# A change to a kernel

A Trainium2 kernel in Tile for eight cores. Each change is traced through the code before it is run; then its result is given, and at the end why.

## The reference

~~~python
import jax, jax.numpy as jnp
from jax import lax
import numpy as np
D_MODEL = 1024
BATCH = 1
SEQ = 1024
DEPTH = 2
P_DIM = 256
N_MIXERS = 2
CONV_WIDTH = 3
M_HEADS = 4
QK_HEAD = D_MODEL // 2 // M_HEADS
V_HEAD = D_MODEL // M_HEADS
QK_DIM = M_HEADS * QK_HEAD
V_DIM = M_HEADS * V_HEAD
MLSTM_IN = 2 * QK_DIM + 2 * V_DIM + 2 * M_HEADS
CHUNK = 64
D_FF = 2816
EPS = 1e-6
N_CONV_LAYERS = (DEPTH + 1) // 2
N_MLSTM_LAYERS = DEPTH // 2
kernel_name = "hybrid_shortconv_mlstm_convglu_sandwich"
def rms_norm(x, g):
    xf = x.astype(jnp.float32)
    y = xf * lax.rsqrt(jnp.mean(xf * xf, axis=-1, keepdims=True) + EPS)
    return (y * g.astype(jnp.float32)).astype(x.dtype)
def causal_dwconv(x, w):
    k = w.shape[0]
    return lax.conv_general_dilated(
        x, w.astype(x.dtype)[:, None, :], window_strides=(1,), padding=((k - 1, 0),),
        dimension_numbers=("NWC", "WIO", "NWC"), feature_group_count=x.shape[-1])
def short_conv_mixer(x, w_in, w_conv, w_out):
    b_gate, c_gate, u = jnp.split(x @ w_in, 3, axis=-1)
    return (b_gate * causal_dwconv(c_gate * u, w_conv)) @ w_out
def mlstm_chunk_step(carry, xs):
    c_state, n_state, m_state = carry
    q, k, v, ig, lf = xs
    b = jnp.cumsum(lf, axis=-1)
    causal = jnp.tril(jnp.ones((CHUNK, CHUNK), dtype=bool))
    log_d = jnp.where(causal, b[..., :, None] - b[..., None, :] + ig[..., None, :], -jnp.inf)
    log_inter = b + m_state[..., None]
    m_row = jnp.maximum(log_inter, jnp.max(log_d, axis=-1))
    w_intra = jnp.exp(log_d - m_row[..., None])
    w_inter = jnp.exp(log_inter - m_row)
    s = jnp.einsum("bhld,bhsd->bhls", q, k) * w_intra
    num = w_inter[..., None] * jnp.einsum("bhld,bhde->bhle", q, c_state) + jnp.einsum("bhls,bhse->bhle", s, v)
    den = w_inter * jnp.einsum("bhld,bhd->bhl", q, n_state) + jnp.sum(s, axis=-1)
    h = num / jnp.maximum(jnp.abs(den), jnp.exp(-m_row))[..., None]
    b_last = b[..., -1]
    log_a = b_last[..., None] - b + ig
    m_new = jnp.maximum(b_last + m_state, jnp.max(log_a, axis=-1))
    decay = jnp.exp(b_last + m_state - m_new)
    w_a = jnp.exp(log_a - m_new[..., None])
    c_new = decay[..., None, None] * c_state + jnp.einsum("bhs,bhsd,bhse->bhde", w_a, k, v)
    n_new = decay[..., None] * n_state + jnp.einsum("bhs,bhsd->bhd", w_a, k)
    return (c_new, n_new, m_new), h
def mlstm_mixer(x, w_in, gate_bias, head_norm, w_out):
    bsz, seq, _ = x.shape
    nc = seq // CHUNK
    q, k, v, o, ig, fg = jnp.split(
        x @ w_in, [QK_DIM, 2 * QK_DIM, 2 * QK_DIM + V_DIM, 2 * QK_DIM + 2 * V_DIM,
                   2 * QK_DIM + 2 * V_DIM + M_HEADS], axis=-1)
    gb = gate_bias.astype(jnp.float32)
    ig = ig.astype(jnp.float32) + gb[:M_HEADS]
    lf = jax.nn.log_sigmoid(fg.astype(jnp.float32) + gb[M_HEADS:])
    def to_chunks(t, dh):
        return t.astype(jnp.float32).reshape(bsz, nc, CHUNK, M_HEADS, dh).transpose(1, 0, 3, 2, 4)
    def gate_chunks(t):
        return t.reshape(bsz, nc, CHUNK, M_HEADS).transpose(1, 0, 3, 2)
    qc = to_chunks(q, QK_HEAD)
    kc = to_chunks(k, QK_HEAD) * (QK_HEAD ** -0.5)
    vc = to_chunks(v, V_HEAD)
    init = (jnp.zeros((bsz, M_HEADS, QK_HEAD, V_HEAD), jnp.float32),
            jnp.zeros((bsz, M_HEADS, QK_HEAD), jnp.float32),
            jnp.zeros((bsz, M_HEADS), jnp.float32))
    _, h = lax.scan(mlstm_chunk_step, init, (qc, kc, vc, gate_chunks(ig), gate_chunks(lf)))
    h = h.transpose(1, 0, 3, 2, 4).reshape(bsz, seq, M_HEADS, V_HEAD)
    h = h * lax.rsqrt(jnp.mean(h * h, axis=-1, keepdims=True) + EPS)
    h = (h.reshape(bsz, seq, V_DIM) * head_norm.astype(jnp.float32)).astype(x.dtype)
    return (h * jax.nn.sigmoid(o)) @ w_out
def conv_glu(x, w_up, w_conv, w_down):
    g, u = jnp.split(x @ w_up, 2, axis=-1)
    return (jax.nn.gelu(causal_dwconv(g, w_conv), approximate=True) * u) @ w_down
def setup_float32(seed: int = 0) -> dict:
    key = jax.random.key(0)
    ks = jax.random.split(key, 24)
    def nrm(k, shape, scale):
        return jax.random.normal(k, shape, jnp.float32) * scale
    def gain(k, shape):
        return 1.0 + 0.05 * jax.random.normal(k, shape, jnp.float32)
    forget_bias = jnp.linspace(3.0, 6.0, M_HEADS, dtype=jnp.float32)
    gate_bias = jnp.concatenate([
        nrm(ks[12], (N_MLSTM_LAYERS, M_HEADS), 0.1),
        forget_bias[None, :] + nrm(ks[13], (N_MLSTM_LAYERS, M_HEADS), 0.1)], axis=-1)
    return {
        "x": nrm(ks[0], (BATCH, SEQ, D_MODEL), 1.0),
        "p": nrm(ks[1], (DEPTH, BATCH, SEQ, P_DIM), 1.0),
        "norm_mix_pre": gain(ks[2], (DEPTH, D_MODEL)),
        "norm_mix_post": gain(ks[3], (DEPTH, D_MODEL)),
        "norm_ffn_pre": gain(ks[4], (DEPTH, D_MODEL)),
        "norm_ffn_post": gain(ks[5], (DEPTH, D_MODEL)),
        "sc_w_in": nrm(ks[6], (N_CONV_LAYERS, D_MODEL, 3 * D_MODEL), D_MODEL ** -0.5),
        "sc_w_conv": nrm(ks[7], (N_CONV_LAYERS, CONV_WIDTH, D_MODEL), CONV_WIDTH ** -0.5),
        "sc_w_out": nrm(ks[8], (N_CONV_LAYERS, D_MODEL, D_MODEL), D_MODEL ** -0.5),
        "ml_w_in": nrm(ks[9], (N_MLSTM_LAYERS, D_MODEL, MLSTM_IN), D_MODEL ** -0.5),
        "ml_gate_bias": gate_bias,
        "ml_head_norm": gain(ks[10], (N_MLSTM_LAYERS, V_DIM)),
        "ml_w_out": nrm(ks[11], (N_MLSTM_LAYERS, V_DIM, D_MODEL), V_DIM ** -0.5),
        "ffn_w_up": nrm(ks[14], (DEPTH, D_MODEL, 2 * D_FF), D_MODEL ** -0.5),
        "ffn_w_conv": nrm(ks[15], (DEPTH, CONV_WIDTH, D_FF), CONV_WIDTH ** -0.5),
        "ffn_w_down": nrm(ks[16], (DEPTH, D_FF, D_MODEL), D_FF ** -0.5),
        "ple_norm_gate": gain(ks[17], (DEPTH, D_MODEL)),
        "ple_w_gate": nrm(ks[18], (DEPTH, D_MODEL, D_MODEL), D_MODEL ** -0.5),
        "ple_w_proj": nrm(ks[19], (DEPTH, P_DIM, D_MODEL), P_DIM ** -0.5),
        "ple_norm_out": gain(ks[20], (DEPTH, D_MODEL)),
    }
def reference_float32(x, p, norm_mix_pre, norm_mix_post, norm_ffn_pre, norm_ffn_post,
              sc_w_in, sc_w_conv, sc_w_out, ml_w_in, ml_gate_bias, ml_head_norm, ml_w_out,
              ffn_w_up, ffn_w_conv, ffn_w_down, ple_norm_gate, ple_w_gate, ple_w_proj, ple_norm_out):
    for i in range(DEPTH):
        j = i // N_MIXERS
        h = rms_norm(x, norm_mix_pre[i])
        if i % N_MIXERS == 0:
            y = short_conv_mixer(h, sc_w_in[j], sc_w_conv[j], sc_w_out[j])
        else:
            y = mlstm_mixer(h, ml_w_in[j], ml_gate_bias[j], ml_head_norm[j], ml_w_out[j])
        x = x + rms_norm(y, norm_mix_post[i])
        y = conv_glu(rms_norm(x, norm_ffn_pre[i]), ffn_w_up[i], ffn_w_conv[i], ffn_w_down[i])
        x = x + rms_norm(y, norm_ffn_post[i])
        gate = jax.nn.sigmoid(rms_norm(x, ple_norm_gate[i]) @ ple_w_gate[i])
        x = x + rms_norm(gate * (p[i] @ ple_w_proj[i]), ple_norm_out[i])
    return x
_drawn_inputs = setup_float32
def setup_float32(seed=0):
    import zlib
    import numpy as np
    out = dict(_drawn_inputs(seed))
    spreads = {}
    factors = {'ple_norm_gate': 3.884}
    for name, (base, spread) in spreads.items():
        noise = np.random.default_rng([zlib.crc32(name.encode()), seed]).standard_normal(out[name].shape)
        drawn = base * np.exp(spread * noise) if base else spread * noise
        out[name] = __import__('jax').numpy.asarray(drawn.astype(out[name].dtype))
    for name, factor in factors.items():
        out[name] = (out[name] * factor).astype(out[name].dtype)
    return out
def setup_inputs():
    return {k: jnp.asarray(v).astype(jnp.bfloat16) for k, v in setup_float32(0).items()}
def reference(**inputs):
    out = reference_float32(**{k: v.astype(jnp.float32) for k, v in inputs.items()})
    return jax.tree.map(lambda v: v.astype(jnp.bfloat16), out)
~~~

## The kernel

This version passes the check below. Parts that the changes do not touch are left out, as marked.

~~~python
import numpy as np
import concourse.bass as bass
from concourse import masks, mybir
from concourse.libnrt import (
    PhysicalAddress,
    get_dma_mask_from_physical,
    logical_to_physical_core_id,
)
from concourse.kernels.custom_comms.operand import DstId, remote_transfer
BF = mybir.dt.bfloat16
F32 = mybir.dt.float32
I32 = mybir.dt.int32
# ... lines 13 to 16 left out
NT = 134
HALO = 6
W = NT // 2
BIG = -1.0e30
NCONST = 32
ENGINES = {mybir.EngineType.PE, mybir.EngineType.Activation, mybir.EngineType.DVE, mybir.EngineType.Pool}
XNS = 2000
def input_shard_spec():
    half = "hbm"
    return {
        "sc_w_conv": (None, None, half),
        "sc_w_out": (None, half, None),
        "ml_head_norm": (None, half),
        "ml_w_out": (None, half, None),
        "ffn_w_conv": (None, None, half),
# ... lines 32 to 48 left out
class Buf:
# ... lines 50 to 53 left out
    def __getitem__(self, key):
        if self.tile is None:
            self.tile = self.make()
        return self.tile[key]
# ... lines 58 to 63 left out
class Graph:
    LAT = {"PE": 150, "ACT": 130, "DVE": 140, "POOL": 130, "SP": 1800}
    def __init__(self):
        self.ops, self.writer, self.readers = [], {}, {}
        self.lead = 0
    TABLES = {"gelu": ("gelu",), "exp": ("exp",), "tanh": ("gelu", "exp"), "softplus": ("softplus",)}
    def op(self, eng, dur, fn, r=(), w=(), lat=None, tab=None):
        return self.any([(eng, dur, fn)], r, w, lat, tab)
    def any(self, choices, r=(), w=(), lat=None, tab=None):
        o = Op(choices, self.LAT[choices[0][0]] if lat is None else lat)
        o.tab = self.TABLES.get(tab)
        o.lead = self.lead
# ... lines 76 to 94 left out
    def order(self):
# ... lines 96 to 100 left out
        for o in self.ops:
            o.rank += o.lead
# ... lines 103 to 108 left out
        while ready:
            best = None
            for o, t in ready.items():
# ... lines 112 to 121 left out
                for eng, dur, fn in o.choices:
# ... lines 123 to 125 left out
                    key = (at // 60 if len(o.choices) == 1 else (at + dur // 4) // 60, -o.rank)
                    if best is None or key < best[0]:
                        best = (key, at, eng, dur, fn, o)
# ... lines 129 to 148 left out
        return sorted(done, key=lambda o: o.start)
    def emit(self, fill):
        end = None
        for o in self.order():
            if o.eng == "PE":
# ... lines 154 to 158 left out
class Kernel:
    def __init__(self, tc, ins, outs, sb, ps):
        self.tc, self.nc, self.ins, self.out = tc, tc.nc, ins, outs[0]
        self.sb, self.ps = sb, ps
        self.flip = 0
        self.loads = []
        self.spreads = {}
    def alt(self):
        self.flip ^= 1
        return self.flip
    def evac(self, out, in_, scale=None):
        if self.alt():
            self.nc.scalar.copy(out=out, in_=in_)
        else:
            self.nc.vector.tensor_copy(out=out, in_=in_)
    def up(self):
        return self.ps.tile([128, 512], F32, name="up", tag="up", bufs=4)
# ... lines 176 to 180 left out
    def pair(self, sends, sem):
        cc = self.cc
        for arm in self.arms():
            r = arm.logical % 8
            e = r % 2
            for to in (1 - e, e):
                d = self.core_of(arm, r - e + to)
                pa = PhysicalAddress.from_phys(d)
                dst, src = sends(e, to)
                cc.remote_dma(
                    dst, src, remote_sem=sem, pid=pa.pnc, routing_id=pa.rid,
# ... lines 192 to 206 left out
        sb = self.sb
# ... lines 208 to 214 left out
    def constants(self):
        nc, sb = self.nc, self.sb
        self.ident = sb.tile([128, 128], BF, name="ident")
        masks.make_identity(nc, self.ident[:])
        self.ident32 = sb.tile([2, 2], F32, name="ident32")
        nc.vector.tensor_copy(out=self.ident32[:], in_=self.ident[0:2, 0:2])
        self.ones_d = sb.tile([128, 128], BF, name="ones_d")
        nc.vector.memset(self.ones_d[:], 1.0 / 1024)
        self.ones_z = sb.tile([128, 128], BF, name="ones_z")
        nc.vector.memset(self.ones_z[:], 1.0 / 4096)
        hi = float(np.frombuffer((np.frombuffer(np.float32(EPS).tobytes(), np.uint32) & 0xFFFF0000).tobytes(), np.float32)[0])
        self.eps_hi = sb.tile([1, 256], BF, name="eps_hi")
        self.eps_lo = sb.tile([1, 256], BF, name="eps_lo")
        for t, v in ((self.eps_hi, hi), (self.eps_lo, EPS - hi)):
            nc.vector.memset(t[:, 0:128], v)
            nc.vector.memset(t[:, 128:256], 1.0)
        self.zeros = sb.tile([128, 512], BF, name="zeros")
        nc.gpsimd.memset(self.zeros[:], 0.0)
        self.ones2 = sb.tile([2, 128], F32, name="ones2")
        nc.vector.memset(self.ones2[:], 1.0)
        self.selneg = sb.tile([2, 2, 128], F32, name="selneg")
        for h in range(2):
            nc.vector.tensor_scalar(
                out=self.selneg[:, h, :], in0=self.ones2[:], scalar1=self.ident32[:, h : h + 1],
                scalar2=-1.0, op0=OP.mult, op1=OP.mult)
        self.negmask = sb.tile([128, 128], BF, name="negmask")
        nc.gpsimd.memset(self.negmask[:], 0.0)
        nc.gpsimd.affine_select(
            out=self.negmask[:], in_=self.negmask[:], pattern=[[1, 128]],
            compare_op=OP.is_ge, fill=BIG, base=0, channel_multiplier=-1)
    def load_small(self):
        nc, sb, ins = self.nc, self.sb, self.ins
        sync = nc.sync
# ... lines 248 to 253 stand in the diff
        halo = nc.s_assert_within(
            sync.snap(p * 256 - ((p + 3) // 4) * 6), 0, 762,
            skip_runtime_bounds_check_because="p is 0 to 3: 0, 250, 506 or 762")
        idx = sync.snap(p * 256 + e * W)
        first = nc.s_assert_within(
            sync.snap(idx - ((idx + 1023) // 1024) * HALO), 0, 829,
            skip_runtime_bounds_check_because="0 on rank 0, else p * 256 + e * 67 - 6")
        xt = self.xt = sb.tile([W, 2, 1024], BF, name="xt", tag="xt")
# ... lines 262 to 268 stand in the diff
        table = nc.inline_tensor(core_constants(), name="core_numbers")
        act = nc.scalar
        apid = act.partition_id()
        self.cn = sb.tile([128, NCONST], F32, name="cn")
        act.dma_start(out=self.cn[:], in_=table[bass.ds(apid, 1), :, :].rearrange("o p c -> (o p) c"))
# ... lines 274 to 312 stand in the diff
        for n, name in enumerate(self.norms):
            for l in range(2):
                i = (n * 2 + l) * 8
                self.gain[name, l] = cols[:, i : i + 8]
        for l in range(2):
# ... lines 318 to 328 stand in the diff
            g.op("DVE", dur, fn, r=[tp], w=["gains"])
    def load_p(self):
        nc, sb, g, sync, pp = self.nc, self.sb, self.g, self.nc.sync, self.ins["p"]
        pt = self.buf([128, 2, 2, 256], BF, "pt", "pt", 1)
# ... lines 333 to 340 stand in the diff
                self.turn_p(l, s, pt, ph)
    def turn_p(self, l, s, pt, ph):
        nc, g = self.nc, self.g
        t = self.pT[l, s] = self.sb.tile([128, 2, NT], BF, name=f"pT{l}{s}")
        tp = self.pbuf([128, 2, NT], BF, "tp", "up", 4)
        def flip():
            for k in range(2):
                nc.tensor.transpose(tp[:, k, HALO:NT], pt[:, l, s, k * 128 : (k + 1) * 128], self.ident[:])
                if s == 0:
                    nc.tensor.transpose(tp[:, k, 0:HALO], ph[:, l, k * 128 : (k + 1) * 128], self.ident[0:6, 0:6])
        g.op("PE", 300, flip, r=[(pt, l), ph], w=[tp])
        self.copy(256, lambda: t[:, :, HALO:NT], lambda: tp[:, :, HALO:NT], [tp], [("pT", l, s, 1)])
        if s == 0:
            g.op("DVE", 90, lambda: nc.vector.tensor_scalar(
                out=t[:, :, 0:HALO], in0=tp[:, :, 0:HALO], scalar1=self.cn[:, 0:1], scalar2=None, op0=OP.mult), r=[tp], w=[("pT", l, s, 0)])
        else:
            g.op("DVE", 90, lambda: nc.vector.tensor_copy(out=t[:, :, 0:HALO], in_=self.pT[l, 0][:, :, 128:NT]), r=[("pT", l, 0, 1)], w=[("pT", l, s, 0)])
    def load_x(self):
        nc, sb, g = self.nc, self.sb, self.g
        self.x = [sb.tile([128, 8, W], BF, name=f"x{s}") for s in range(2)]
        for s in self.leading(0, 1):
            tp = self.pbuf([128, 8, 72], BF, "tp", "up", 4)
            x = self.x[s]
            def flip(s=s, tp=tp):
                for k in range(8):
                    nc.tensor.transpose(tp[:, k, 0:W], self.xt[:, s, k * 128 : (k + 1) * 128], self.ident[0:W, 0:W])
            g.op("PE", 500, flip, r=[("xt", s)], w=[tp])
            g.op("DVE", 340, lambda tp=tp, x=x: nc.vector.tensor_copy(out=x[:], in_=tp[:, :, 0:W]), r=[tp], w=[("x", s)])
            if s == 0:
                g.op("DVE", 100, lambda x=x: nc.vector.tensor_scalar(
                    out=x[:, :, 0:HALO], in0=x[:, :, 0:HALO], scalar1=self.cn[:, 1:2], scalar2=None, op0=OP.mult), r=[("x", s)], w=[("x", s)])
    AHEAD = 6
    def load(self, out, in_):
        d = self.nc.sync.dma_start(out=out, in_=in_)
        if len(self.loads) >= self.AHEAD:
            self.tc.add_manual_dep(
                d.ins, self.loads[-self.AHEAD].ins.name,
                mybir.DependencyInfo(mybir.DependencyClass.Sync, mybir.DependencyReason.DATA), reason="pace")
        self.loads.append(d)
    def load_in(self, w, segs, tag):
        total = sum(n for _, n in segs)
        t = self.buf([128, 8, total], BF, "w_" + tag, "w_" + tag, 1)
        def go():
            at = 0
            for start, n in segs:
                src = w[:, bass.ds(start, n)].rearrange("(k p) c -> p k c", p=128)
                kk = max(1, min(8, 512 // n))
                for k in range(0, 8, kk):
# ... lines 389 to 395 stand in the diff
        e = self.e
        self.wsc = [
            self.load_in(w, [(e * 512 + (1024 * seg + 256 * j), 256) for seg in range(3)], f"in{j}") for j in range(2)
        ]
    def load_out(self, w, nk, tag):
        res = []
        for i in range(2):
            t = self.buf([128, nk, 512], BF, f"w_{tag}{i}", f"w_{tag}{i}", 1)
            def go(i=i, t=t):
                src = w[:, i * 512 : i * 512 + 512].rearrange("(k p) c -> p k c", p=128)
                for k in range(nk):
                    self.load(t[:, k], src[:, k])
            self.g.op("SP", nk * 400, go, w=[t])
            res.append(t)
        return res
    GROUPS = ((0, 3), (3, 3), (6, 3), (9, 2))
    def load_up(self, l):
        w = self.ins["ffn_w_up"][l]
        e = self.e
        self.wup = []
        for g, (c0, n) in enumerate(self.GROUPS):
            self.wup.append(self.load_in(
                w, [(e * 1408 + (c0 * 128 + 2816 * gu), n * 128) for gu in range(2)], f"up{g}"))
    def load_ple(self, l):
        wg, wp = self.ins["ple_w_gate"][l], self.ins["ple_w_proj"][l]
        gate = self.wgate = self.buf([128, 8, 512], BF, "w_gate", "w_gate", 1)
        proj = self.wproj = self.buf([128, 2, 512], BF, "w_proj", "w_proj", 1)
        def go():
            for k in range(8):
                self.load(gate[:, k], wg[k * 128 : k * 128 + 128, :])
        self.g.op("SP", 3200, go, w=[gate])
        self.g.op("SP", 800, lambda: self.load(proj[:], wp.rearrange("(k p) c -> p k c", p=128)), w=[proj])
    def load_ml(self):
        w = self.ins["ml_w_in"][0]
# ... lines 430 to 435 left out
    def pbuf(self, shape, dtype, name, tag, bufs):
        return Buf(self.ps, shape, dtype, name, tag, bufs)
    def upbuf(self):
        return self.pbuf([128, 512], F32, "up", "up", 4)
    def spread(self, key):
        if key not in self.spreads:
            name, _ = key
            t = self.buf([128, 8, W], BF, "g_" + name, "g_" + name, 1)
            self.g.op("POOL", 600, lambda: self.nc.gpsimd.tensor_copy(
                out=t[:], in_=self.gain[key].unsqueeze(2).to_broadcast([128, 8, W])), r=["gains_0" if name == "norm_mix_pre" else "gains"], w=[t])
            self.spreads[key] = t
        return self.spreads[key]
# ... lines 448 to 457 left out
    def warm(self, n):
        t = self.ps.tile([128, 512], F32, name="warm", tag="warm", bufs=1)
        for _ in range(n):
            self.nc.tensor.matmul(t[:], lhsT=self.ident[:], rhs=self.zeros[:], start=True, stop=True)
    def inv_rms(self, sq, ones, name):
        nc, g = self.nc, self.g
        ms = self.pbuf([128, 256], F32, "ms", "ms", 1)
# ... lines 465 to 469 left out
        g.op("PE", 330, mm, r=[(sq, 0), (sq, 1)], w=[ms])
# ... lines 471 to 479 left out
    def squares(self, src, key):
        nc, g = self.nc, self.g
        sq = self.buf([128, 8, W], BF, "sq", "sq", 2)
        for i in range(2):
            a = slice(i * 4, i * 4 + 4)
            act = lambda a=a: nc.scalar.activation(out=sq[:, a], in_=src()[:, a], func=AF.Square)
            dve = lambda a=a: nc.vector.tensor_tensor(out=sq[:, a], in0=src()[:, a], in1=src()[:, a], op=OP.mult)
            g.any([("ACT", 320, act), ("DVE", 210, dve)], r=[key], w=[(sq, i)])
# ... lines 488 to 495 left out
        g.any([("DVE", 350, lambda: nc.vector.tensor_tensor(out=xg[:], in0=x[:], in1=gn[:], op=OP.mult)),
               ("POOL", 1150, lambda: nc.gpsimd.tensor_tensor(out=xg[:], in0=x[:], in1=gn[:], op=OP.mult))], r=[("x", s), gn], w=[xg])
        r = self.inv_rms(sq, self.ones_d, "rpre")
        g.op("DVE", 350, lambda: nc.vector.tensor_tensor(out=xg[:], in0=xg[:], in1=self.bcast(r), op=OP.mult), r=[xg, r], w=[xg])
        g.op("POOL", 350, lambda: self.gather_send(s, xg), r=[xg], w=[("h", s)], lat=self.XLAT)
    XLAT = 2200
    def post(self, s, gain, summed):
# ... lines 503 to 505 left out
        src, key = (lambda: rs[:, 0]), ("rs", s)
        if not summed:
            ys = self.buf([128, 8, W], BF, "ys", "ys", 2)
            g.op("DVE", 350, lambda: nc.vector.tensor_tensor(out=ys[:], in0=rs[:, 0], in1=rs[:, 1], op=OP.add), r=[("rs", s)], w=[ys])
            src, key = (lambda: ys[:]), ys
        sq = self.squares(src, key)
        yg = self.buf([128, 8, W], BF, "yg", "yg", 2)
        g.any([("DVE", 350, lambda: nc.vector.tensor_tensor(out=yg[:], in0=src(), in1=gn[:], op=OP.mult)),
               ("POOL", 1150, lambda: nc.gpsimd.tensor_tensor(out=yg[:], in0=src(), in1=gn[:], op=OP.mult))], r=[key, gn], w=[yg])
        r = self.inv_rms(sq, self.ones_z if summed else self.ones_d, "rpost")
        g.op("DVE", 350, lambda: nc.vector.tensor_tensor(out=yg[:], in0=yg[:], in1=self.bcast(r), op=OP.mult), r=[yg, r], w=[yg])
        g.op("DVE", 350, lambda: nc.vector.tensor_tensor(out=x[:], in0=x[:], in1=yg[:], op=OP.add), r=[yg, ("x", s)], w=[("x", s)])
    def down(self, s, w, act, nk, at, keys=None):
        nc, g = self.nc, self.g
        part = self.buf([128, 2, 8, W], BF, "part", "part", 2)
        keys = keys or [(act, k) for k in range(nk)]
        for m in range(8):
            y = self.pbuf([128, NT], F32, "y", "y", 2)
            def mm(m=m, y=y):
                for k in range(nk):
                    nc.tensor.matmul(
                        y[:], lhsT=w[m // 4][:, k, (m % 4) * 128 : (m % 4 + 1) * 128],
                        rhs=act[:, k, at : at + NT], start=(k == 0), stop=(k == nk - 1))
            g.op("PE", 69 * nk, mm, r=[w[m // 4]] + keys, w=[y])
            out = lambda m=m: part[:, :, m]
            src = lambda y=y: y[:].rearrange("p (e t) -> p e t", e=2)
            g.any([("ACT", 165, lambda o=out, i=src: nc.scalar.copy(out=o(), in_=i())),
                   ("DVE", 205, lambda o=out, i=src: nc.vector.tensor_copy(out=o(), in_=i()))], r=[y], w=[(part, m)])
        g.op("POOL", 350, lambda: self.reduce_send(s, part), r=[(part, m) for m in range(8)], w=[("rs", s)], lat=self.XLAT)
    def sem(self):
        self.nsem += 1
        return self.cc.sems[self.nsem - 1]
    def pad(self, s):
        self.npad += 1
        i = s * 3 + self.npad % 3
        return ("pad", i), self.pads[i]
# ... lines 542 to 548 stand in the diff
        return cv
    def sc_up(self, s, act):
        nc, g, h = self.nc, self.g, self.h[s]
        for j in range(4):
            w = self.wsc[j // 2]
            o = (j % 2) * 128
            up = self.upbuf()
            for i, seg in enumerate((1, 2, 0)):
                def mm(i=i, seg=seg, w=w, o=o, up=up):
                    for k in range(8):
                        nc.tensor.matmul(
                            up[:, i * NT : (i + 1) * NT], lhsT=w[:, k, seg * 256 + o : seg * 256 + o + 128],
                            rhs=h[:, :, k], start=(k == 0), stop=(k == 7))
                g.op("PE", 552, mm, r=[("h", s), w], w=[(up, i)])
            csb = self.buf([128, NT], BF, "csb", "gl", 4)
            g.op("ACT", 165, lambda up=up, csb=csb: nc.scalar.copy(out=csb[:], in_=up[:, 0:NT]), r=[(up, 0)], w=[csb])
            key, cu = self.pad(s)
            g.op("DVE", 210, lambda up=up, csb=csb, cu=cu: nc.vector.tensor_tensor(
                out=cu[:, 2 : NT + 2], in0=up[:, NT : 2 * NT], in1=csb[:], op=OP.mult), r=[(up, 1), csb], w=[key])
            cv = self.conv(cu, key, [self.sconv[:, t, j : j + 1] for t in range(3)])
            g.op("DVE", 210, lambda up=up, cv=cv, j=j: nc.vector.tensor_tensor(
                out=act[:, j, :], in0=up[:, 2 * NT : 3 * NT], in1=cv[:], op=OP.mult), r=[(up, 2), cv], w=[(act, j)])
    def ffn_up(self, s, l, act):
        nc, g, h = self.nc, self.g, self.h[s]
        for j in range(11):
# ... lines 574 to 576 left out
            up = self.upbuf()
            for i in range(2):
                def mm(i=i, w=w, at=i * width + o, up=up):
                    for k in range(8):
                        nc.tensor.matmul(
                            up[:, i * NT : (i + 1) * NT], lhsT=w[:, k, at : at + 128], rhs=h[:, :, k], start=(k == 0), stop=(k == 7))
                g.op("PE", 552, mm, r=[("h", s), w], w=[(up, i)])
            key, gs = self.pad(s)
            g.any([("ACT", 165, lambda up=up, gs=gs: nc.scalar.copy(out=gs[:, 2 : NT + 2], in_=up[:, 0:NT])),
                   ("DVE", 205, lambda up=up, gs=gs: nc.vector.tensor_copy(out=gs[:, 2 : NT + 2], in_=up[:, 0:NT]))], r=[(up, 0)], w=[key])
            cv = self.conv(gs, key, [self.fconv[:, l, t, j : j + 1] for t in range(3)])
            gl = self.buf([128, NT], BF, "gl", "gl", 4)
            g.op("ACT", 165, lambda cv=cv, gl=gl: nc.scalar.activation(out=gl[:], in_=cv[:], func=AF.Gelu_apprx_tanh), r=[cv, ("gelus", l)], w=[gl], tab="gelu")
            g.op("DVE", 210, lambda up=up, gl=gl, j=j: nc.vector.tensor_tensor(
                out=act[:, j], in0=up[:, NT : 2 * NT], in1=gl[:], op=OP.mult), r=[(up, 1), gl], w=[(act, j)])
    def ple(self, s, l):
# ... lines 593 to 596 left out
        for m in range(4):
            up = self.upbuf()
            def mp(m=m, up=up):
                for k in range(2):
                    nc.tensor.matmul(up[:, NT : 2 * NT], lhsT=wproj[:, k, m * 128 : (m + 1) * 128], rhs=self.pT[l, s][:, k], start=(k == 0), stop=(k == 1))
            def mg(m=m, up=up):
                for k in range(8):
                    nc.tensor.matmul(up[:, 0:NT], lhsT=wgate[:, k, m * 128 : (m + 1) * 128], rhs=h[:, :, k], start=(k == 0), stop=(k == 7))
            g.op("PE", 552, mg, r=[("h", s), wgate], w=[(up, 0)])
            g.op("PE", 138, mp, r=[wproj, ("h", s), ("pT", l, s, 0), ("pT", l, s, 1)], w=[(up, 1)])
            th = self.buf([128, NT], BF, "th", "gl", 4)
            g.op("ACT", 165, lambda up=up, th=th: nc.scalar.activation(out=th[:], in_=up[:, 0:NT], func=AF.Tanh, scale=0.5), r=[(up, 0)], w=[th], tab="tanh")
            g.op("DVE", 210, lambda up=up, th=th, m=m: nc.vector.scalar_tensor_tensor(
                out=z[:, :, m], in0=two(th[:]), scalar=1.0, in1=two(up[:, NT : 2 * NT]), op0=OP.add, op1=OP.mult), r=[(up, 1), th], w=[(z, m)])
        g.op("POOL", 350, lambda: self.gate_send(s, z), r=[(z, m) for m in range(4)], w=[("rs", s)], lat=self.XLAT)
    def mlstm_tiles(self):
        T = 256
        sb = self.sb
# ... lines 615 to 620 left out
        self.V = self.buf([128, 2, 2, 257], BF, "V", "pt", 1)
# ... lines 622 to 625 left out
        self.PE_ = self.buf([128, 2, 384], BF, "PE", "PE", 1)
        self.X = self.buf([128, 2, 2, 257], F32, "X", "xt", 1)
    def mlstm_in(self, b):
# ... lines 629 to 632 left out
        cols = slice(c0, c1)
        hm = self.buf([128, 8, 128], BF, "hm", "fact", 2)
        g.op("DVE", 200, lambda: nc.vector.tensor_copy(out=hm[:, :, 0 : W - HALO], in_=h[:, 0, :, HALO:W]), r=[("h", b)], w=[(hm, 0)])
        g.op("DVE", 200, lambda: nc.vector.tensor_copy(out=hm[:, :, W - HALO : 128], in_=h[:, 1]), r=[("h", b)], w=[(hm, 1)])
# ... lines 637 to 641 left out
        for i in (1, 0):
            g.op("PE", 552, lambda i=i: proj(upg[0:2, i * 128 : i * 128 + 128], lambda k: wgt[:, k, i * 2 : i * 2 + 2], lambda k: hm[:, k]), r=H + [wgt], w=[(upg, i)])
        g.op("ACT", 200, lambda: nc.scalar.activation(
            out=graw[:, 1, cols], in_=upg[0:2, 128:256], func=AF.Softplus, scale=-1.0, bias=self.gbias[:, 1:2]),
# ... lines 646 to 650 left out
        before = [("SA", k, 0) for k in range(2)] if b else []
        g.op("DVE", 330, lambda: nc.vector.tensor_tensor_scan(
            out=SA[:, 0, cols], data0=self.onesr[:], data1=graw[:, 1, cols], initial=first(0, 0.0), op0=OP.mult, op1=OP.add),
            r=[("sp", b)] + before[:1], w=[("SA", 0, b)])
        g.op("DVE", 270, lambda: nc.vector.scalar_tensor_tensor(
            out=arow[:, cols], in0=upg[0:2, 0:128], scalar=self.gbias[:, 0:1], in1=SA[:, 0, cols], op0=OP.add, op1=OP.add),
            r=[(upg, 0), ("SA", 0, b)], w=[("a", b)])
        g.op("DVE", 330, lambda: nc.vector.tensor_tensor_scan(
            out=SA[:, 1, cols], data0=self.onesr[:], data1=arow[:, cols], initial=first(1, -3.0e38), op0=OP.mult, op1=OP.max),
            r=[("a", b)] + before[1:], w=[("SA", 1, b)])
        cp = self.pbuf([128, 512], F32, "colp", "up", 4)
        def columns():
            for i, row in enumerate((arow[:, cols], SA[:, 1, cols], SA[:, 0, cols])):
                nc.tensor.matmul(cp[:, i * 2 : i * 2 + 2], lhsT=row, rhs=self.ident32[:], start=True, stop=True)
        g.op("PE", 700, columns, r=[("a", b), ("SA", 0, b), ("SA", 1, b)], w=[cp])
        g.op("DVE", 90, lambda: nc.vector.tensor_copy(out=col[:, b].rearrange("p i h -> p (i h)"), in_=cp[:, 0:6]), r=[cp], w=[("col", b)])
        g.op("PE", 1000, lambda: proj(upk[:, 0:256], lambda k: hm[:, k], lambda k: wkv[:, k, 0:256]), r=H + [wkv], w=[upk])
        g.op("DVE", 340, lambda: nc.vector.tensor_scalar(out=kn[:, b], in0=upk[:, 0:256], scalar1=128.0 ** -0.5, scalar2=None, op0=OP.mult), r=[upk], w=[(kn, b)])
        for i in range(2):
            g.op("PE", 1000, lambda i=i: proj(upv[:, i * 256 : i * 256 + 256], lambda k: hm[:, k], lambda k: wkv[:, k, 256 + i * 256 : 512 + i * 256]), r=H + [wkv], w=[(upv, i)])
            self.copy(256, lambda i=i: V[:, b, i, 0:256], lambda i=i: upv[:, i * 256 : i * 256 + 256], [(upv, i)], [(V, b, i)])
        g.op("POOL", 60, lambda: nc.gpsimd.memset(V[:, b, :, 256:257], 1.0), r=H, w=[(V, b, 2)])
        tp = self.pbuf([128, 256], BF, "tp", "up", 4)
        def flip():
            for i in range(2):
                nc.tensor.transpose(tp[:, i * 128 : i * 128 + 128], kn[:, b, i * 128 : i * 128 + 128], self.ident[:])
        g.op("PE", 140, flip, r=[(kn, b)], w=[tp])
        self.copy(256, lambda: KT[:, :, cols], lambda: tp[:].rearrange("p (h t) -> p h t", h=2), [tp], [(KT, b)])
        for i in range(2):
            g.op("PE", 552, lambda i=i: proj(upq[:, i * 128 : i * 128 + 128], lambda k: wqo[:, k, i * 128 : i * 128 + 128], lambda k: hm[:, k]), r=H + [wqo], w=[(upq, i)])
        self.copy(256, lambda: QT[:, :, cols], lambda: upq[:, 0:256].rearrange("p (h t) -> p h t", h=2), [(upq, 0), (upq, 1)], [(QT, b)])
        for i in range(2):
            g.op("PE", 1000, lambda i=i: proj(upo[:, i * 256 : i * 256 + 256], lambda k: hm[:, k], lambda k: wqo[:, k, 256 + i * 256 : 512 + i * 256]), r=H + [wqo], w=[(upo, i)])
            g.op("ACT", 280, lambda i=i: nc.scalar.activation(
                out=G[:, b, i * 256 : i * 256 + 256], in_=upo[:, i * 256 : i * 256 + 256], func=AF.Tanh, scale=0.5), r=[(upo, i)], w=[(G, b, i)], tab="tanh")
# ... lines 686 to 688 left out
        for i in range(2):
            ap_, sT, X1 = self.upbuf(), self.upbuf(), self.upbuf()
            def gap(i=i, ap_=ap_):
                row = SA[:, 1, cols]
# ... lines 693 to 695 left out
                nc.tensor.matmul(ap_[:, n - 128 : n], lhsT=self.ident[:], rhs=self.negmask[:], start=False, stop=True)
            g.op("PE", 300 + 240 * b, gap, r=[("SA", 1, b)], w=[ap_])
# ... lines 698 to 701 left out
            def scores(i=i, sT=sT):
                for q in range(b + 1):
                    nc.tensor.matmul(sT[:, q * 128 : q * 128 + 128], lhsT=KT[:, i, q * 128 : q * 128 + 128], rhs=QT[:, i, cols], start=True, stop=True)
            keep = [(P, i, b, q) for q in range(b + 1)]
            g.op("PE", 80 * (b + 1), scores, r=[(KT, q) for q in range(b + 1)] + [(QT, b)], w=[sT])
            g.op("DVE", 210 if b == 0 else 340, lambda i=i, sT=sT: nc.vector.tensor_tensor(
                out=P[:, i, at : at + n], in0=sT[:, 0:n], in1=P[:, i, at : at + n], op=OP.mult), r=[sT] + keep, w=keep)
# ... lines 709 to 711 left out
            g.op("PE", 120 * (b + 1), intra, r=keep + [(V, q, j) for q in range(b + 1) for j in (i, 2)], w=[X1])
            self.copy(257, lambda i=i: X[:, b, i], lambda X1=X1: X1[:, 0:257], [X1], [(X, b, i)])
    def copy(self, n, out, src, r, w):
        nc = self.nc
        self.g.any([("ACT", 70 + (n * 5) // 6, lambda: nc.scalar.copy(out=out(), in_=src())),
                    ("DVE", 70 + n * 21 // 20, lambda: nc.vector.tensor_copy(out=out(), in_=src()))], r=r, w=w)
    def mlstm(self):
        nc, sb, g = self.nc, self.sb, self.g
# ... lines 720 to 726 left out
        pay = self.buf([128, 264], F32, "pay", "ph", 1)
# ... lines 728 to 732 left out
        g.op("PE", 150, lambda: nc.tensor.matmul(tot[:, 0:4], lhsT=self.ones2[:], rhs=diag[:].rearrange("p a b -> p (a b)"), start=True, stop=True), r=["diag"], w=[tot])
# ... lines 734 to 740 left out
        for h in range(2):
            S = self.upbuf()
            for b in range(2):
                k_in = lambda b=b, h=h: kn[:, b, h * 128 : h * 128 + 128]
                g.any([("DVE", 165, lambda b=b, h=h, k_in=k_in: nc.vector.tensor_scalar(out=kw[:, b, h], in0=k_in(), scalar1=wcol[:, b, h : h + 1], scalar2=None, op0=OP.mult)),
                       ("ACT", 290, lambda b=b, h=h, k_in=k_in: nc.scalar.activation(out=kw[:, b, h], in_=k_in(), func=AF.Copy, scale=wcol[:, b, h : h + 1]))],
# ... lines 747 to 750 left out
            g.op("PE", 250, state, r=[(kw, b, h) for b in range(2)] + [(V, b, j) for b in range(2) for j in (h, 2)], w=[S])
            self.copy(257, lambda h=h: pay[:, 0:257].bitcast(BF)[:, h * 257 : h * 257 + 257], lambda S=S: S[:, 0:257], [S], [(pay, 2 + h)])
# ... lines 753 to 779 left out
        for h in range(2):
            g.any([("ACT", 420, lambda h=h: nc.scalar.activation(out=C32[:, h], in_=S(0, h), func=AF.Copy, scale=coef[:, h, 0:1])),
                   ("DVE", 330, lambda h=h: nc.vector.tensor_scalar(out=C32[:, h], in0=S(0, h), scalar1=coef[:, h, 0:1], scalar2=None, op0=OP.mult))],
# ... lines 783 to 789 left out
        for h in range(2):
            for b in range(2):
                g.any([("ACT", 420, lambda b=b, h=h: nc.scalar.activation(out=X[:, b, h], in_=X[:, b, h], func=AF.Copy, scale=ws[:, 0, b, h : h + 1])),
                       ("DVE", 330, lambda b=b, h=h: nc.vector.tensor_scalar(out=X[:, b, h], in0=X[:, b, h], scalar1=ws[:, 0, b, h : h + 1], scalar2=None, op0=OP.mult))],
                      r=["ws", (X, b, h)], w=[(X, b, h)])
                X2 = self.upbuf()
                g.op("PE", 130, lambda b=b, h=h, X2=X2: nc.tensor.matmul(
# ... lines 797 to 813 left out
        for b in (1, 0):
            Hn = self.buf([128, 512], BF, "Hn", "ys", 2)
            for h in range(2):
# ... lines 817 to 819 left out
                tp = self.pbuf([128, 2, 128], BF, "tp", "up", 4)
                def flip(b=b, h=h, Hn=Hn, tp=tp):
                    for c in range(2):
                        nc.tensor.transpose(tp[:, c], Hn[:, (h * 2 + c) * 128 : (h * 2 + c + 1) * 128], self.ident[:])
                g.op("PE", 140, flip, r=[(Hn, h)], w=[tp])
                for c in range(2):
                    o = lambda b=b, c=h * 2 + c: H[:, c, HALO + b * 128 : HALO + b * 128 + 128]
                    gn = self.hnorm[:, h * 2 + c : h * 2 + c + 1]
                    g.any([("ACT", 280, lambda o=o, tp=tp, c=c, gn=gn: nc.scalar.activation(out=o(), in_=tp[:, c], func=AF.Copy, scale=gn)),
                           ("DVE", 210, lambda o=o, tp=tp, c=c, gn=gn: nc.vector.tensor_scalar(out=o(), in0=tp[:, c], scalar1=gn, scalar2=None, op0=OP.mult))],
                          r=[tp], w=[(H, b, h * 2 + c)])
# ... lines 831 to 833 left out
        dve(80, lambda: nc.vector.tensor_scalar(out=H[:, :, 0:HALO], in0=self.hhalo[:], scalar1=cn[:, 0:1], scalar2=None, op0=OP.mult), ["hhalo"], [(H, "halo")])
        return H
    def send_state(self, pay):
        cc, sem = self.cc, self.sem()
        for arm in self.arms():
# ... lines 839 to 846 left out
            for q, mask in todo:
# ... lines 848 to 850 left out
                transfers.append(remote_transfer(
                    dst_ids=[DstId(rid=pa.rid, pnc=pa.pnc)], dma_engine_mask=mask, remote_sem=sem.sem,
                    src=pay[:], dst=self.slots[:, j]))
# ... lines 854 to 864 left out
    def finish(self, s):
        nc, g, x = self.nc, self.g, self.x[s]
        o = self.buf([W, 1024], BF, "o", "hh", 2)
        for i, eng in enumerate(("DVE", "ACT")):
            tp = self.pbuf([128, 512], BF, "tp", "up", 4)
            def flip(i=i, tp=tp):
                for c in range(4):
                    nc.tensor.transpose(tp[0:W, c * 128 : (c + 1) * 128], x[:, i * 4 + c], self.ident[:])
            g.op("PE", 280, flip, r=[("x", s)], w=[tp])
            copy = nc.vector.tensor_copy if i == 0 else nc.scalar.copy
            g.op(eng, 480, lambda i=i, tp=tp, copy=copy: copy(out=o[:, i * 512 : i * 512 + 512], in_=tp[0:W, :]), r=[tp], w=[(o, i)])
# ... lines 876 to 890 left out
        for at, c, e, o in ((0, n, 0, HALO), (n, W, 1, 0)):
            for a in range(0, c, 32):
                b = min(c, a + 32)
                self.nc.sync.dma_start(out=out[s, :, at + a : at + b], in_=g[e, :, o + a : o + b])
    def run(self):
        nc, tc, sb = self.nc, self.tc, self.sb
        shared = self.allocate_receive()
        with tc.collective(replica_groups=[list(range(8))], shared_outs=shared, sems=32) as cc:
            self.cc, self.nsem = cc, 0
            self.body()
    def body(self):
        with self.tc.manual_schedule(engines=ENGINES):
            self.layers()
        pid = self.nc.sync.partition_id()
        with self.tc.If(pid < 1):
            for s in (1, 0):
                self.store(s)
    def layers(self):
        nc, sb = self.nc, self.sb
        E, L = 0, 1
        g = self.g = Graph()
        self.constants()
        self.load_small()
        self.pads = [sb.tile([128, NT + 2], BF, name=f"pad{i}") for i in range(6)]
        self.npad = 0
        for t in self.pads:
            nc.gpsimd.memset(t[:], 0.0)
        self.load_x()
# ... lines 919 to 924 stand in the diff
        self.load_ple(0)
        self.load_p()
        for s in self.leading(E, L):
            self.pre_norm(s, ("norm_mix_pre", 0))
        for s in self.leading(E, L):
            act = self.buf([128, 4, NT], BF, "scact", "scact", 2)
            self.sc_up(s, act)
            self.down(s, wout, act, 4, 0)
        self.load_ml()
        wout = self.load_out(self.ins["ml_w_out"][0], 4, "out")
        self.mlstm_tiles()
        for s in self.leading(E, L):
            self.mixed(0, s)
            self.ffn(0, s, wdown)
        self.load_up(1)
        wdown = self.load_out(self.ins["ffn_w_down"][1], 11, "down")
        for s in self.leading(E, L):
            self.gated(0, s)
            self.next_layer(s)
        for s in (E, L):
            self.mlstm_in(s)
        self.load_ple(1)
        g.lead = 0
        H = self.mlstm()
        for s in self.leading(L, E):
            ends = [(H, b, c) for b in range(s + 1) for c in range(4)] + ([(H, "halo")] if s == 0 else [])
# ... lines 951 to 959 left out
    def leading(self, first, second):
        self.g.lead = 30000
        yield first
        self.g.lead = 0
# ... lines 964 to 967 left out
    def ffn(self, l, s, wdown):
        act = self.buf([128, 11, NT], BF, "fact", "fact", 2)
# ... lines 970 to 978 left out
def kernel(tc, ins, outs):
    with tc.sbuf_pool(name="sb", bufs=1) as sb, tc.psum_pool(name="ps", bufs=1) as ps:
        Kernel(tc, ins, outs, sb, ps).run()
~~~

## The check

Each version is built for the chip and then run in the instruction-level simulator with its race detector on. The run must end, and the outputs must be finite and agree with the reference within bounds. A version can fail by a data race, a semaphore race, a deadlock, NaN or inf, wrong values, a read of memory that it has not written, or a refusal by the build. The simulator fills memory that was never written with NaN and refuses most reads of bytes that still belong to an earlier tile. Tile gives a tile its slot at its first write; tiles of one tag take their slots in the order in which the code first writes them, while other ready work may be reordered; a deadlock over slots is found when the kernel is built.

## Change 1, to the kernel above

~~~diff
--- before.py
+++ after.py
@@ -248,6 +248,7 @@
         pid = sync.partition_id()
         self.e = sync.snap(pid % 2)
         p = sync.snap(pid // 2)
+        self.e2 = sync.snap(self.e * 2)
         e = self.e
         x, pp = ins["x"], ins["p"]
         start = sync.snap(p * 256)
@@ -262,7 +263,7 @@
         sync.dma_start(out=xt[0:HALO, 0], in_=x[0, bass.ds(first, HALO), :])
         sync.dma_start(out=xt[HALO:W, 0], in_=x[0, bass.ds(idx, W - HALO), :])
         sync.dma_start(out=xt[:, 1], in_=x[0, bass.ds(idx + 128 - HALO, W), :])
-        for key, ns in ((("xt", 0), 2000), (("xt", 1), 2700), ("rows_0", 2500), ("rows", 7000)):
+        for key, ns in ((("xt", 0), 2000), (("xt", 1), 2700), ("rows_0", 2500)):
             self.g.op("INPUT", 0, lambda: None, w=[key], lat=ns)
         self.g.op("SP", 2000, lambda: None).lead = 1000000
         self.start, self.halo = start, halo
@@ -274,39 +275,46 @@
         self.norms = ["norm_mix_post", "norm_ffn_pre", "norm_ffn_post", "ple_norm_gate", "ple_norm_out"]
         self.rows_0 = sb.tile([16, 128], BF, name="rows_0")
         act.dma_start(out=self.rows_0[:], in_=ins["norm_mix_pre"].rearrange("l (c p) -> (l c) p", p=128))
+        self.rows_s = sb.tile([12, 128], BF, name="rows_s")
+        act.dma_start(out=self.rows_s[:], in_=ins["sc_w_conv"][0].rearrange("t (c p) -> (t c) p", p=128))
         ready = sb.tile([2, 2], F32, name="ready")
         act.activation(out=ready[:], in_=self.ident32[:], func=AF.Tanh)
+    def load_rows(self, after):
+        nc, sb, g, ins = self.nc, self.sb, self.g, self.ins
+        sync = nc.sync
         self.rows_a = sb.tile([96, 128], BF, name="rows_a")
-        for n, name in enumerate(self.norms):
-            act.dma_start(out=self.rows_a[n * 16 : n * 16 + 16, :], in_=ins[name].rearrange("l (c p) -> (l c) p", p=128))
-        act.dma_start(out=self.rows_a[80:92, :], in_=ins["sc_w_conv"][0].rearrange("t (c p) -> (t c) p", p=128))
-        act.dma_start(out=self.rows_a[92:96, :], in_=ins["ml_head_norm"][0].rearrange("(c p) -> c p", p=128))
         self.rows_b = sb.tile([66, 128], BF, name="rows_b")
-        act.dma_start(out=self.rows_b[:], in_=ins["ffn_w_conv"].rearrange("l t (c p) -> (l t c) p", p=128))
-        gb = ins["ml_gate_bias"]
-        ae2 = act.snap((apid % 2) * 2)
         self.gbias16 = sb.tile([2, 2], BF, name="gbias16")
-        for i in range(2):
-            act.dma_start(
-                out=self.gbias16[:, i : i + 1],
-                in_=gb[0, bass.ds(ae2 + 4 * i, 2)].rearrange("(a b) -> a b", b=1))
+        def go():
+            for n, name in enumerate(self.norms):
+                sync.dma_start(out=self.rows_a[n * 16 : n * 16 + 16, :], in_=ins[name].rearrange("l (c p) -> (l c) p", p=128))
+            sync.dma_start(out=self.rows_a[80:84, :], in_=ins["ml_head_norm"][0].rearrange("(c p) -> c p", p=128))
+            sync.dma_start(out=self.rows_b[:], in_=ins["ffn_w_conv"].rearrange("l t (c p) -> (l t c) p", p=128))
+            for i in range(2):
+                sync.dma_start(
+                    out=self.gbias16[:, i : i + 1],
+                    in_=ins["ml_gate_bias"][0, bass.ds(self.e2 + 4 * i, 2)].rearrange("(a b) -> a b", b=1))
+        g.op("SP", 4000, go, r=[after], w=["rows"]).lead = 200000
     def prepare_first(self):
         nc, sb, g = self.nc, self.sb, self.g
-        tp = self.pbuf([128, 16], BF, "tp", "up", 4)
-        cols = sb.tile([128, 16], F32, name="cols0")
-        g.op("PE", 60, lambda: nc.tensor.transpose(tp[:], self.rows_0[:], self.ident[0:16, 0:16]), r=["rows_0"], w=[tp])
-        g.op("DVE", 80, lambda: nc.vector.tensor_copy(out=cols[:], in_=tp[:]), r=[tp], w=["gains_0"])
+        tp = self.pbuf([128, 32], BF, "tp", "up", 4)
+        cols = sb.tile([128, 28], F32, name="cols0")
+        def flip():
+            nc.tensor.transpose(tp[:, 0:16], self.rows_0[:], self.ident[0:16, 0:16])
+            nc.tensor.transpose(tp[:, 16:28], self.rows_s[:], self.ident[0:12, 0:12])
+        g.op("PE", 120, flip, r=["rows_0"], w=[tp])
+        g.op("DVE", 80, lambda: nc.vector.tensor_copy(out=cols[:], in_=tp[:, 0:28]), r=[tp], w=["gains_0"])
+        self.sconv = cols[:, 16:28].rearrange("p (t c) -> p t c", c=4)
         self.gain = {("norm_mix_pre", l): cols[:, l * 8 : l * 8 + 8] for l in range(2)}
     def prepare_small(self):
         nc, sb, g = self.nc, self.sb, self.g
         tp = self.pbuf([128, 256], BF, "tp", "up", 4)
         def flip():
-            nc.tensor.transpose(tp[:, 0:96], self.rows_a[:], self.ident[0:96, 0:96])
+            nc.tensor.transpose(tp[:, 0:84], self.rows_a[0:84, :], self.ident[0:84, 0:84])
             nc.tensor.transpose(tp[:, 128:194], self.rows_b[:], self.ident[0:66, 0:66])
         g.op("PE", 120, flip, r=["rows"], w=[tp])
         cols = sb.tile([128, 96], F32, name="cols")
         self.fconv = sb.tile([128, 2, 3, 11], F32, name="fconv")
-        self.sconv = cols[:, 80:92].rearrange("p (t c) -> p t c", c=4)
         self.hnorm = sb.tile([128, 4], F32, name="hnorm")
         self.gbias = sb.tile([2, 2], F32, name="gbias")
         halfg = sb.tile([128, 2, 8], F32, name="halfg")
@@ -318,11 +326,11 @@
             self.gain["ple_half", l] = halfg[:, l]
         copy, scaled = nc.vector.tensor_copy, lambda out, in_, by: nc.vector.tensor_scalar(out=out, in0=in_, scalar1=by, scalar2=None, op0=OP.mult)
         for dur, fn in (
-            (160, lambda: copy(out=cols[:], in_=tp[:, 0:96])),
+            (160, lambda: copy(out=cols[:, 0:84], in_=tp[:, 0:84])),
             (130, lambda: copy(out=self.fconv[:].rearrange("p l t c -> p (l t c)"), in_=tp[:, 128:194])),
             (80, lambda: scaled(halfg[:, 0], self.gain["ple_norm_out", 0], 0.5)),
             (80, lambda: scaled(halfg[:, 1], self.gain["ple_norm_out", 1], 0.5)),
-            (80, lambda: scaled(self.hnorm[:], cols[:, 92:96], 8.0)),
+            (80, lambda: scaled(self.hnorm[:], cols[:, 80:84], 8.0)),
             (80, lambda: copy(out=self.gbias[:, 0:1], in_=self.gbias16[:, 0:1])),
             (80, lambda: scaled(self.gbias[:, 1:2], self.gbias16[:, 1:2], -1.0)),
         ):
@@ -333,8 +341,8 @@
         ph = self.buf([6, 2, 256], BF, "ph", "ph", 1)
         for l in range(2):
             g.op("SP", 400, lambda l=l: sync.dma_start(
-                out=pt[:, l], in_=pp[l, 0, bass.ds(self.start, 256), :].rearrange("(s p) d -> p s d", p=128)), w=[(pt, l)])
-        g.op("SP", 100, lambda: sync.dma_start(out=ph[:], in_=pp[:, 0, bass.ds(self.halo, 6), :].rearrange("l t d -> t l d")), w=[ph])
+                out=pt[:, l], in_=pp[l, 0, bass.ds(self.start, 256), :].rearrange("(s p) d -> p s d", p=128)), r=["rows"], w=[(pt, l)]).lead = 100000
+        g.op("SP", 100, lambda: sync.dma_start(out=ph[:], in_=pp[:, 0, bass.ds(self.halo, 6), :].rearrange("l t d -> t l d")), r=["rows"], w=[ph]).lead = 100000
         self.pT = {}
         for l in range(2):
             for s in range(2):
@@ -389,7 +397,7 @@
                     k2 = min(8, k + kk)
                     self.load(t[:, k:k2, at : at + n], src[:, k:k2])
                 at += n
-        self.g.op("SP", max(100, int(total * 6.2)), go, w=[t])
+        self.g.op("SP", max(100, int(total * 7)), go, w=[t])
         return t
     def load_sc(self):
         w = self.ins["sc_w_in"][0]
@@ -542,7 +550,7 @@
     def conv(self, src, key, w):
         nc, g = self.nc, self.g
         cv = self.buf([128, NT], F32, "cv", "cv", 4)
-        g.op("ACT", 300, lambda: nc.scalar.activation(out=cv[:], in_=src[:, 2 : NT + 2], func=AF.Copy, scale=w[2]), r=[key, "gains"], w=[cv])
+        g.op("ACT", 300, lambda: nc.scalar.activation(out=cv[:], in_=src[:, 2 : NT + 2], func=AF.Copy, scale=w[2]), r=[key, "gains_0"], w=[cv])
         for i in (1, 0):
             g.op("DVE", 270, lambda i=i: nc.vector.scalar_tensor_tensor(
                 out=cv[:], in0=src[:, i : NT + i], scalar=w[i], in1=cv[:], op0=OP.mult, op1=OP.add), r=[key, cv], w=[cv])
@@ -919,6 +927,7 @@
         self.prepare_first()
         self.prepare_small()
         self.load_sc()
+        self.load_rows(self.wsc[1])
         wout = self.load_out(self.ins["sc_w_out"][0], 4, "out")
         self.load_up(0)
         wdown = self.load_out(self.ins["ffn_w_down"][0], 11, "down")
~~~

### Trace

1. Hunks in order.
- `load_small`, register: adds `self.e2 = sync.snap(self.e * 2)`.
- `load_small`, inputs: `("rows", 7000)` leaves the INPUT list, so no `INPUT` op writes the graph key `"rows"`.
- `rows_s`, bf16 [12,128], takes `sc_w_conv` from the ACT queue. The loads of `rows_a`, `rows_b` and `gbias16` move into `load_rows`, an SP op with `r=[after], w=["rows"]`, lead 200000.
- `prepare_first`: `tp` grows to [128,32], `cols0` to [128,28]; a second transpose is added; `self.sconv` is now columns 16:28.
- `prepare_small`: transposes 84 rows instead of 96, copies `cols[:, 0:84]`, and `hnorm` comes from columns 80:84.
- `load_p`: its DMAs gain `r=["rows"]` and lead 100000.
- `load_in`: the duration estimate changes from 6.2 to 7 per column.
- `conv`: its ACT op reads `"gains_0"` instead of `"gains"`.
- `layers`: `self.load_rows(self.wsc[1])` is inserted after `self.load_sc()`.

2. The register. `self.e` is `pid % 2`, so 0 or 1, and `e2` is 0 or 2. The slices `bass.ds(self.e2 + 4 * i, 2)` start at 0 or 2 for i=0 and at 4 or 6 for i=1; the last ends at 8, the length of `gate_bias`. The register belongs to sync and the DMA is issued from sync. The values equal those of the old `ae2`, so this access stays in bounds.

3. `rows_s` and the first preparation. Half of `sc_w_conv` is [3,512], which as `(t c) p` gives 3*4 = 12 rows of 128. The destination has 12 partitions. The transpose takes [12,128] with a 12x12 identity and writes `tp[:, 16:28]`. Column 16 in bf16 is byte 32, and 12 elements are an even count, so each pair fills one aligned 4-byte word as the Trainium skill's PSUM page asks of a 2-byte transpose. The first transpose ends at column 16. The whole tile is 64 bytes, inside one bank. The DVE copy reads 0:28, all of it written, into 28 fp32 columns.

4. Does anything wait for the `rows_s` DMA? The graph reads only `"rows_0"`, but the DMA is issued in `load_small`, ahead of the emission of the graph's ops. The tile `rows_s` therefore already has a writer when `flip` is emitted, and the tile tracking supplies the wait. `self.sconv` is set in `prepare_first`, and `(t c)` with c=4 indexes `[:, t, j:j+1]` as before.

5. The row layout of `rows_a`. Five norms fill rows 0 to 79, `ml_head_norm` (512 values in 4 rows) fills 80 to 83, and rows 84 to 95 stay unwritten. The new transpose reads `rows_a[0:84, :]` with `ident[0:84, 0:84]` into 84 columns. The second still starts at column 128 (byte 256) and holds 66. `cols[:, 84:96]` is never written, yet the gains end at column 80 and `hnorm` at 84. With the loads done, no stale column would be read.

6. `conv` on `"gains_0"`. For `sc_up` the weights lie in `cols0`, and `"gains_0"` is its key. For `ffn_up` they are `self.fconv`, written by the second DVE op under `"gains"`. Can an FFN convolution be emitted before that copy? Its source pad comes from `up`, whose matmuls need `("h", s)`. The `h` of the FFN follows a pre-norm with a `gn` tile from `spread`, and `spread` reads `"gains"` for every name except `norm_mix_pre`. The path through `h` restores the order, as far as the printed lines show it.

7. Where does `"rows"` get its writer now? The order in `layers` is `self.prepare_first()`, `self.prepare_small()`, `self.load_sc()`, then `self.load_rows(self.wsc[1])`. `prepare_small` registers `g.op("PE", 120, flip, r=["rows"], w=[tp])`. Formerly the INPUT loop in `load_small` had already registered `"rows"`. Now, when this op is created, no op has written `"rows"`; the sole writer, `g.op("SP", 4000, go, r=[after], w=["rows"])`, is created two calls later.

8. Does the graph resolve keys late, so that a later writer still counts? The body of `any` after `o.lead` is left out. The state is `self.ops, self.writer, self.readers = [], {}, {}`, one current writer per key. Keys such as `("x", s)`, `("h", s)` and `("rs", s)` are written many times and each reader must mean the latest earlier writer: `post` reads `("x", s)` and writes `("x", s)` in the same op. This works only if dependences follow creation order. So `flip` receives no edge from the load. By the usual meaning of `readers`, the load receives an edge after `flip` instead.

9. Run the order. `flip` has no input dependence beyond its PSUM buffer and is ready near time 0. The load depends on `self.wsc[1]`, the second `load_in`. Each has total 768, so its duration is int(768*7) = 5376 ns; behind the 2000 ns SP op, two of them end near 12.7 µs, plus the SP latency. The load's lead raises its rank only among ready ops and cannot make it ready sooner. Even without the reverse edge, `flip` would be placed far ahead on PE. `rows_a` and `rows_b` exist as Python objects, because `load_rows` creates them while the graph is built, so `flip` finds the names.

10. What `flip` then touches. The first emitted access to `rows_a` is the transpose's read of 84 rows, and to `rows_b` the read of 66 rows. Their DMAs are emitted later. Tile tracking can make those DMAs wait for the read, not the read for the DMAs. No memset covers either tile. The DVE copies follow, among them `copy(out=self.gbias[:, 0:1], in_=self.gbias16[:, 0:1])`, whose only read key is `tp`; it too reads `gbias16` before its DMA. So the transpose reads bytes that nothing has written. The tile tracking orders accesses by emission, so this is not an unordered pair.

11. `load_p`. Its ops are created after `load_rows`, so `r=["rows"]` finds the SP writer. The chain is `flip`, load, `pt` and `ph`, and it contains no path back to `flip`. No cycle arises from these edges. The change in `load_in` touches only estimates. The added bytes (`rows_s` 256 and 48 more for `cols0` per partition) are small.

12. Weighing. The register, row numbering, new transpose and `conv` key hold on the printed lines. The misplaced registration of `"rows"` is met on every schedule: `prepare_small` reads three tiles before their only loads. NaN would follow through the gains, but the read of unwritten bytes comes first. A build that rejects a tile read with no slot is the nearest alternative. The forecast is a failure by a read of never-written memory; the remaining doubt is the left-out part of `any`.

Verdict before the run: it reads memory that it has not written, or goes out of bounds (chance of passing: 8 in 100).

### Result

The version produced NaN or inf.

~~~text
concourse.bass_interp.WorkerFailure: Worker process crashed during simulation: 1 (exit code 1), 2 (exit code 1), 3 (exit code 1), 4 (exit code 1), 5 (exit code 1), 6 (exit code 1), 7 (exit code 1), 8 (exit code 1)
Worker 1 raised bass_rust.NonfiniteError: tp_206 has 10752 nan elements, 100%
(The other workers' errors are in this exception's `raised`, and on stderr.)
~~~

## Trying a fix

Steps 7 to 10 found it. `tp_206` with 10752 NaN elements is 128 x 84: the transpose of unwritten `rows_a[0:84, :]`. The reader in `prepare_small` must be created after `load_rows` writes `"rows"`; moving that call also covers `rows_b` and `gbias16`.

~~~diff
--- before.py
+++ after.py
@@ -926,7 +926,7 @@
         self.load_x()
         self.prepare_first()
-        self.prepare_small()
         self.load_sc()
         self.load_rows(self.wsc[1])
+        self.prepare_small()
         wout = self.load_out(self.ins["sc_w_out"][0], 4, "out")
         self.load_up(0)
~~~

The transposes now get an edge from the SP load, so all three tiles are written first. `load_sc` and `load_rows` use nothing that `prepare_small` makes, and every later reader of `"gains"` is still created after it. No tile is added, so space is unchanged. What remains is a shifted order of the `up` slots, or a hidden fault in an FFN `conv` that relies on the path through `h`; both seem unlikely. Chance of passing: 87 in 100.

The patched version passed the check.

The pass confirms that creating the readers of `"rows"` after its SP writer removes the NaN; the patched version was not run on a chip. The patch cures the fault with only the needed order and gives up no part of the change. No run tested the `conv`, `load_in` or `load_p` hunk alone, so none is proven by itself.

## Why change 1 failed

A graph op depends on the last writer of a key registered before it, as `post` with `("x", s)` requires. Before the change, direct emission in `load_small` supplied the wait by tile tracking.

On a chip (not run) the transpose would also run before the load, read whatever SBUF held, and spread wrong gains, `fconv` and `hnorm`; the printed code shows the load coming later, so the harm is real.

The trace in hindsight. Steps 7 to 10 decided it, and the mechanism is confirmed. Step 12 names the wrong failure: its forecast was "a failure by a read of never-written memory", with the NaN ranked behind that. The simulator let the read through and reported the NaN in the output of the transpose itself, before any gain was made from it; so the words of step 12 that the "NaN would follow through the gains" also place it too late. Recounted and sound: int(768*7) = 5376, 2000 + 2*5376 = 12752 ns, 64 bytes for [32] bf16, 256 and 48 added bytes. Step 8 rested partly on the left-out body of `any`; the failure and the pass after a change of creation order alone fit its reading. The pass of the patched version shows no fault from the register, `rows_s` or the `conv` key in the simulator, though none of them was tested alone.

To carry over. When a load moves from direct emission into a scheduled op that is created later, check that every op that needs the loaded data and names its key is created after that op; otherwise the key gives it no edge from the load.
